# A change to a kernel

A Trainium2 kernel in raw Bass. Each change is traced through the code before it is run; then its result is given, and at the end why.

## The inputs

From the reference program:

~~~python
D_MODEL = 1024
BATCH = 1
SEQ = 512
DEPTH = 2
HEAD_DIM = 64
N_TOK_HEADS = 12
TOK_W = N_TOK_HEADS * HEAD_DIM
N_MEM_HEADS = 4
MEM_W = N_MEM_HEADS * HEAD_DIM
MIX_W = TOK_W + MEM_W
N_MEM = 256
Q_BLOCK = 128
DECAY_LORA = 64
AAA_LORA = 64
GATE_LORA = 128
RWKV_SHIFT_W = 3 * TOK_W + DECAY_LORA + AAA_LORA + GATE_LORA
RWKV_IN_W = RWKV_SHIFT_W + MEM_W
FOX_IN_W = 4 * TOK_W + N_TOK_HEADS + MEM_W
N_EXPERTS = 64
TOP_K = 6
D_EXPERT = 256
D_SHARED = 256
ROUTED_SCALE = 2.5
EXPERT_BLOCK = 128
N_FOX_LAYERS = (DEPTH + 1) // 2
N_RWKV_LAYERS = DEPTH // 2
DEEPNORM_ALPHA = (2 * DEPTH) ** 0.25
DEEPNORM_BETA = (8 * DEPTH) ** -0.25
LN_EPS = 1e-5
GN_EPS = 64e-5
kernel_name = 'hybrid_fox_rwkv7_memxattn_moe_deepnorm'
~~~

The reference program's inputs, by name, type and shape:

~~~text
x: float32 [1, 512, 1024]
mem: float32 [1, 256, 1024]
mem_ln_g: float32 [1024]
mem_ln_b: float32 [1024]
w_mem_kv: float32 [1024, 512]
fox_w_in: float32 [1, 1024, 3340]
fox_b_f: float32 [1, 12]
rwkv_w_in: float32 [1, 1024, 2816]
rwkv_mu: float32 [1, 2560]
rwkv_w0: float32 [1, 768]
rwkv_w2: float32 [1, 64, 768]
rwkv_a0: float32 [1, 768]
rwkv_a2: float32 [1, 64, 768]
rwkv_g2: float32 [1, 128, 768]
rwkv_k_k: float32 [1, 768]
rwkv_k_a: float32 [1, 768]
rwkv_r_k: float32 [1, 12, 64]
rwkv_lnx_g: float32 [1, 768]
rwkv_lnx_b: float32 [1, 768]
w_out: float32 [2, 1024, 1024]
ln1_g: float32 [2, 1024]
ln1_b: float32 [2, 1024]
w_router: float32 [2, 1024, 64]
router_bias: float32 [2, 64]
w_exp_gate: float32 [2, 64, 1024, 256]
w_exp_up: float32 [2, 64, 1024, 256]
w_exp_down: float32 [2, 64, 256, 1024]
w_sh_gate: float32 [2, 1024, 256]
w_sh_up: float32 [2, 1024, 256]
w_sh_down: float32 [2, 256, 1024]
ln2_g: float32 [2, 1024]
ln2_b: float32 [2, 1024]
~~~

## The kernel

This version passes the check below. Parts that the changes do not touch are left out, as marked.

~~~python
from contextlib import ExitStack
import numpy as np
import concourse.bass as bass
from concourse import mybir
F32, BF16, F16, I32, U32 = mybir.dt.float32, mybir.dt.bfloat16, mybir.dt.float16, mybir.dt.int32, mybir.dt.uint32
ALU, ACT, AX = mybir.AluOpType, mybir.ActivationFunctionType, mybir.AxisListType
P = 128
D = 1024
T = 512
NT = T // P
KD = D // P
DEPTH = 2
HD = 64
NH = 12
NMH = 4
TOKW = NH * HD
MEMW = NMH * HD
NMEM = 256
E = 64
# ... lines 20 to 31 left out
BY_VECTOR = 2
BY_TENSOR = TOPK - BY_VECTOR
FIXED = 4
ROUNDS = 5
HALF = (PAIRS - 2) // ROUNDS // 2
ROUTED_SCALE = 2.5
ALPHA = (2 * DEPTH) ** 0.25
LN_EPS = 1e-5
# ... lines 40 to 45 stand in the diff
    def __init__(self, eng, sem, start=0):
        self.eng, self.sem, self.n = eng, sem, start
    def inc(self, ins):
        ins.then_inc(self.sem, 1)
        self.n = self.n + 1
        return ins
    def __call__(self, ins):
        self.inc(ins)
        self.eng.wait_ge(self.sem, self.n)
# ... lines 55 to 58 left out
    def sem(self, name):
        self.sems.append(self.nc.alloc_semaphore(name=name))
        return self.sems[-1]
# ... lines 62 to 69 left out
def constants(K, scope):
    nc = K.nc
    def sb(name, shape, dt=F32):
        return scope.enter_context(nc.sbuf_tensor(name, shape, dt))
    K.ident = sb("ident", [P, P])
    K.before = sb("before", [P, P], BF16)
    K.ident16 = sb("ident16", [P, P], BF16)
    K.causal = sb("causal", [P, P], BF16)
    K.upto = sb("upto_f32", [P, P])
    K.ones = sb("ones_f32", [P, P])
    K.heads = sb("heads", [P, P])
    K.masks4 = sb("masks4", [P, 4 * P], BF16)
    K.level = sb("level", [P, 7, P], BF16)
    K.blocks = sb("blocks", [P, P // BW, BW], BF16)
    K.ones16 = sb("ones16", [P, P], BF16)
    K.iota_e = sb("iota_e", [P, E])
    K.iota_s = sb("iota_s", [P, LEVELS, 2, SLOTS], F16)
    K.even = sb("even", [P, MAX_PASSES // 2])
    K.iota_j = sb("iota_j", [P, TOPK])
    K.levels = sb("levels", [P, EXTRA])
    K.rev_e = sb("rev_e", [P, E])
    K.rev_col = sb("rev_col", [P, 1])
    K.rank_at = sb("rank_at", [P, E])
    K.is_sorted = sb("is_sorted", [P, 1])
    K.fixed_rank = sb("fixed_rank", [P, 1])
    K.e_col16 = sb("e_col16", [P, 1], BF16)
    K.slot_cols = sb("slot_cols", [P, NT, PAIRS, 4], BF16)
    K.rank = sb("rank", [P, NT, E])
    K.gates = sb("gates", [P, NT, TOPK])
    K.plan_pair = sb("plan_pair", [1, MAX_PASSES + 4], I32)
    K.plan_level = sb("plan_level", [1, MAX_PASSES + 4], I32)
    K.plan_slot = sb("plan_slot", [1, MAX_PASSES + 4], I32)
    K.plan_turn = sb("plan_turn", [1, MAX_PASSES + 4], I32)
    K.plan_end = sb("plan_end", [1, PAIRS], I32)
    K.plan_turns = sb("plan_turns", [1, 1], I32)
    K.plan_expert = sb("plan_expert", [1, E], I32)
    scratch = sb("iota_scratch", [P, T // 2], I32)
    K.constants_made = scope.enter_context(nc.semaphore("constants_made"))
    ranked = K.rank_at[:, 4:E].rearrange("p (i j k) -> p i j k", i=ROUNDS, k=2)
    def make(pool):
        step = Chain(pool, K.constants_made)
        step.inc(pool.memset(K.ident[:], 0.0))
        step.inc(pool.memset(K.before[:], 1.0))
        step.inc(pool.memset(K.ones16[:], 1.0))
        step.inc(pool.memset(K.ident16[:], 0.0))
        step.inc(pool.memset(K.causal[:], 0.0))
        step.inc(pool.memset(K.upto[:], 1.0))
        step.inc(pool.memset(K.ones[:], 1.0))
        step.inc(pool.memset(K.rank[:], -1.0))
        step(pool.memset(K.slot_cols[:], 0.0))
        step.inc(pool.affine_select(out=K.ident[:], in_=K.ident[:], compare_op=ALU.not_equal, fill=1.0, base=0,
                                    pattern=[[-1, P]], channel_multiplier=1))
        K.ident_made = step.n
        step.inc(pool.affine_select(out=K.ident16[:], in_=K.ident16[:], compare_op=ALU.not_equal, fill=1.0, base=0,
                                    pattern=[[-1, P]], channel_multiplier=1))
        step.inc(pool.affine_select(out=K.causal[:], in_=K.causal[:], compare_op=ALU.is_ge, fill=-1e30, base=0,
                                    pattern=[[-1, P]], channel_multiplier=1))
        step.inc(pool.affine_select(out=K.upto[:], in_=K.upto[:], compare_op=ALU.is_ge, fill=0.0, base=0,
                                    pattern=[[1, P]], channel_multiplier=-1))
        step.inc(pool.affine_select(out=K.before[:], in_=K.before[:], compare_op=ALU.is_ge, fill=0.0, base=-1,
                                    pattern=[[1, P]], channel_multiplier=-1))
        for dst, pattern, base, mult in (
# ... lines 132 to 139 left out
            n = int(np.prod(dst.shape[1:]))
            made = scratch[:, 0:n]
            step(pool.iota(made, pattern=pattern, base=base, channel_multiplier=mult))
            if len(dst.shape) == 3:
                made = made.rearrange("p (l s) -> p l s", l=dst.shape[1])
            elif len(dst.shape) == 4:
                made = made.rearrange("p (i j k) -> p i j k", i=dst.shape[1], k=dst.shape[3])
            step(pool.tensor_copy(dst, made))
# ... lines 148 to 162 left out
        for lv in range(6, -1, -1):
            below = K.level[:, lv - 1, :] if lv else K.ident[:]
            step(pool.tensor_tensor(K.level[:, lv, :], K.level[:, lv, :], below, ALU.subtract))
# ... lines 166 to 171 left out
        K.all_made = step.n
    return make
class FirstPass:
    def __init__(self, K, L, scope):
        def sb(name, shape, dt):
            return scope.enter_context(K.nc.sbuf_tensor(f"first_{name}{L}", shape, dt, side="right"))
        def sem(name):
            return scope.enter_context(K.nc.semaphore(f"first_{name}{L}"))
        self.K = K
# ... lines 181 to 187 left out
        K = self.K
# ... lines 189 to 208 left out
        K = self.K
# ... lines 210 to 216 left out
class SharedExpert:
    def __init__(self, K, L):
# ... lines 219 to 221 left out
        self.src = K.in_["w_sh_down"][L].rearrange("(j p) d -> p j d", p=P)
# ... lines 223 to 228 left out
        self.loaded = scope.enter_context(K.nc.semaphore(f"w_shd{L}_loaded"))
# ... lines 230 to 233 left out
    def load_down(self, eng, room):
        self.w = room.rearrange("p (j d) -> p j d", j=2)
        eng.dma_start(self.w, self.src).then_inc(self.loaded, 16)
def routed_experts_tables(K, L, shared):
    nc, X, XT, ident = K.nc, K.X, K.XT, K.ident
    B = K.banks
    with Phase(nc) as scope:
        def sb(name, shape, dt=F32):
            return scope.enter_context(nc.sbuf_tensor(f"{name}{L}", shape, dt))
        def sem(name):
            return scope.sem(f"route{L}_{name}")
# ... lines 245 to 282 left out
        with nc.Block() as block:
# ... lines 284 to 344 left out
            def _(act):
                act.activation(negexp[:], B[2][:, 0:NT * E].rearrange("p (t e) -> p t e", t=NT), ACT.Exp, scale=-1.0).then_inc(negexp_done, 1)
                for j in range(2):
                    act.wait_ge(sh_gu, j + 1)
                    act.activation(sh_e[:, j, :], B[j][:], ACT.Sigmoid).then_inc(sh_exp, 1)
            @block.vector
            def _(dve):
# ... lines 352 to 391 left out
                at = B[4][:, 0:NT * E].rearrange("p (t e) -> p t e", t=NT)
# ... lines 393 to 440 left out
def load_expert(K, sp, L, e, slot, a, m, third=None):
    name = ("w_exp_gate", "w_exp_up", "w_exp_down")[m]
    src = K.in_[name].rearrange("l e r c -> (l e) r c")[bass.ds(L * E + e, 1)]
    src = src.rearrange("e (p k) f -> p (e k f)", p=P)
    sp.dma_start(third[m][a] if slot == 2 else K.W[:, slot, a, m, :], src).then_inc((K.w_gate, K.w_up, K.w_dn)[m][slot], 16)
def expert_loop(K, L, shared, out=None, next_weights=None):
    nc, B, ident = K.nc, K.banks, K.ident
    with Phase(nc) as scope:
        def sb(name, shape, dt=F32):
            return scope.enter_context(nc.sbuf_tensor(f"{name}{L}", shape, dt))
        def sem(name):
            return scope.sem(f"experts{L}_{name}")
# ... lines 453 to 535 left out
        def keep_xt(eng, s, n, half):
            eng.wait_ge(x_turned, 2 * n + 1 + half)
            dst = xt_room[:, (2 + s) * D + half * 512:(2 + s) * D + half * 512 + 512]
# ... lines 539 to 571 left out
        def down(pe, n, turn, w):
# ... lines 573 to 576 left out
            for half in range(2):
                for j in range(2):
                    for a in range(2):
                        at = j * D + half * 512
# ... lines 581 to 583 left out
        def keep_y(eng, s, n, half):
            wait_from(eng, stored[s], through(n - 2, s))
            eng.wait_ge(down_done, 2 * n + 1 + half)
            dst = y[s][:, half * 512:half * 512 + 512]
            if half == 0:
                eng.activation(dst, B[5][:], ACT.Copy).then_inc(y_a, 1)
            else:
                eng.tensor_copy(dst, B[6][:]).then_inc(y_d, 1)
# ... lines 592 to 726 left out
class Combination:
    def __init__(self, K, L, scope, shared, out, next_weights, room):
        def sem(name):
            return scope.sem(f"combine{L}_{name}")
        self.K, self.shared, self.out, self.next_weights = K, shared, out, next_weights
# ... lines 732 to 748 left out
        K, ln = self.K, self.ln
# ... lines 750 to 758 left out
    def products(self, pe):
        B, shared = self.K.banks, self.shared
        pe.wait_ge(shared.loaded, 16)
# ... lines 762 to 784 left out
    def sums(self, dve):
        K, X, B = self.K, self.K.X, self.K.banks
        step = Chain(dve, self.added)
# ... lines 788 to 803 left out
    def scale(self, act):
        K = self.K
        for t in range(NT):
            for j in range(BY_TENSOR):
                act.activation(self.diagonal[:, t, j, :], K.ident[:], ACT.Copy,
                               scale=K.gates[:, t, BY_VECTOR + j:BY_VECTOR + j + 1]).then_inc(self.diagonals, 1)
# ... lines 810 to 815 left out
class LayerNorm:
    def __init__(self, K, scope, name, g, b, room=None):
        nc = K.nc
        self.src = (g, b)
# ... lines 820 to 827 left out
        self.loaded = scope.sem(f"{name}_loaded")
# ... lines 829 to 832 left out
    def load(self, eng):
        for dst, src in zip((self.g, self.b), self.src):
            eng.dma_start(dst[:], src.broadcast_to([P, D])).then_inc(self.loaded, 16)
    def normalize(self, dve, x, t):
        step = Chain(dve, self.steps, t * 3)
# ... lines 838 to 842 left out
        if t == 0:
            dve.wait_ge(self.loaded, 32)
        ins = dve.scalar_tensor_tensor(x, x, self.mv[:, 0:1], self.g[:], ALU.subtract, ALU.mult)
# ... lines 846 to 853 left out
class TileTurner:
    def __init__(self, K, scope, name, banks):
        self.K, self.banks = K, banks
# ... lines 857 to 859 left out
    def turn(self, pe, ln, t):
# ... lines 861 to 863 left out
        for half in range(2):
            bank = self.banks[2 * t + half]
            for q in range(4):
                last = pe.transpose(bank[:, q * P:(q + 1) * P], self.K.Xk[:, t, 4 * half + q, :], self.K.ident[:])
            last.then_inc(self.turned, 1)
    def parts(self, t, half):
        dst = self.K.XT[:, 4 * half:4 * half + 4, t * P:(t + 1) * P]
        return dst, self.banks[2 * t + half][:].rearrange("p (q t) -> p q t", q=4)
    def copy(self, act, t):
        for half in range(2 if t < NT - 1 else 1):
            act.wait_ge(self.turned, 2 * t + half + 1)
            act.activation(*self.parts(t, half), ACT.Copy).then_inc(self.by_act, 1)
# ... lines 876 to 882 left out
class Turner:
    def __init__(self, K, scope, name, src, dst, n_tiles, n_blocks=KD, n_banks=4):
        self.n_banks = n_banks
        self.K, self.dst, self.n_tiles, self.n_blocks, self.src = K, dst, n_tiles, n_blocks, src
# ... lines 887 to 889 left out
    def turn(self, pe):
        for k in range(self.n_blocks):
            if k >= 4:
                pe.wait_ge(self.by_dve if k % 2 else self.by_act, (k - 4) // 2 + 1)
            for t in range(self.n_tiles):
                last = pe.transpose(self.K.banks[k % self.n_banks][:, t * P:(t + 1) * P], self.src[:, t, k, :], self.K.ident[:])
            last.then_inc(self.turned, 1)
    def turn_by_tiles(self, pe, tile_loaded):
        for t in range(self.n_tiles):
            pe.wait_ge(tile_loaded[t], 16)
            for k in range(self.n_blocks):
                ins = pe.transpose(self.K.banks[k][:, t * P:(t + 1) * P], self.src[:, t, k, :], self.K.ident[:])
                if t == self.n_tiles - 1:
                    ins.then_inc(self.turned, 1)
    def copy_even(self, act):
        for k in range(0, self.n_blocks, 2):
            act.wait_ge(self.turned, k + 1)
            act.activation(self.dst[:, k, :], self.K.banks[k % self.n_banks][:, 0:self.n_tiles * P], ACT.Copy).then_inc(self.by_act, 1)
    def copy_odd(self, dve):
        for k in range(1, self.n_blocks, 2):
            dve.wait_ge(self.turned, k + 1)
            dve.tensor_copy(self.dst[:, k, :], self.K.banks[k % self.n_banks][:, 0:self.n_tiles * P]).then_inc(self.by_dve, 1)
    def await_block(self, eng, k):
        eng.wait_ge(self.by_dve if k % 2 else self.by_act, k // 2 + 1)
    def await_all(self, eng):
        eng.wait_ge(self.by_act, self.n_blocks // 2)
        eng.wait_ge(self.by_dve, self.n_blocks // 2)
WC = 256
def fox_layer(K, L, j, make_constants):
    nc, B, arena = K.nc, K.banks, K.arena
    at = [0]
    def carve(parts, shape):
        n = int(np.prod(shape))
        view = arena[0:parts, at[0]:at[0] + n]
        at[0] += n
        return view.rearrange("p (a b) -> p a b", a=shape[0])
    qT = carve(P, (NH // 2, T))
    kT = carve(P, (NH // 2, T))
    v = carve(P, (NT, TOKW))
    sgT = carve(P, (TOKW // P, T))
    qmT = carve(P, (NMH // 2, T))
# ... lines 931 to 937 stand in the diff
    MT = room[:, NM * D:NM * D + KD * NMEM].rearrange("p (k t) -> p k t", k=KD)
    w_in = K.in_["fox_w_in"][j].rearrange("(p k) n -> p k n", k=KD)
    mem_room = ExitStack()
    K.k_memT = mem_room.enter_context(nc.sbuf_tensor("k_memT", [P, NMH // 2, NMEM], F32, side="right"))
    c_parts = mem_room.enter_context(nc.sbuf_tensor("c_parts", [P, NH // 2, T], BF16, side="right"))
    K.v_mem = mem_room.enter_context(nc.sbuf_tensor("v_mem", [P, NMEM // P, MEMW], F32, side="right"))
    with Phase(nc) as scope:
        def sb(name, shape, dt=F32):
# ... lines 946 to 952 stand in the diff
        fl = room[0:NH, NM * D:NM * D + T]
        cT = sb("foxcT", [NH, T])
        chunks = [("q", c) for c in range(3)] + [("k", c) for c in range(3)] + [("v", c) for c in range(3)] \
            + [("g", c) for c in range(3)] + [("m", 0)]
        first_col = {"q": 0, "k": TOKW, "v": 2 * TOKW, "g": 3 * TOKW, "m": 4 * TOKW + NH}
        turner = Turner(K, scope, "fox_turn", K.X[:].rearrange("p t (q k) -> p t k q", k=KD), K.XT, NT, n_banks=KD)
        x_loaded = [sem(f"x_loaded{t}") for t in range(NT)]
        loaded = [sem(f"loaded{s}") for s in range(NB)]
        loaded_f, made, kept_a, kept_d = sem("loaded_f"), sem("made"), sem("kept_a"), sem("kept_d")
        f_made, f_steps, f_act, c_kept, c_moved = (sem(n) for n in ("f_made", "f_steps", "f_act", "c_kept", "c_moved"))
        ones_row = sem("ones_row")
        part = [sb(f"fox_part{i}", [NH, T], BF16) for i in range(3)]
        ln = LayerNorm(K, scope, "mem_ln", K.in_["mem_ln_g"].rearrange("(a d) -> a d", a=1),
                       K.in_["mem_ln_b"].rearrange("(a d) -> a d", a=1))
        mem_turner = Turner(K, scope, "mem_turn", M.rearrange("p t (q k) -> p t k q", k=KD), MT, NM)
# ... lines 968 to 973 stand in the diff
                for t in range(NT):
                    sp.dma_start(K.X[:, t, :], K.in_["x"][0, t * P:(t + 1) * P, :]).then_inc(x_loaded[t], 16)
                sp.dma_start(wf[:], w_in[:, :, 4 * TOKW:4 * TOKW + NH]).then_inc(loaded_f, 16)
                sp.dma_start(bf[:], K.in_["fox_b_f"][j].rearrange("(h a) -> h a", a=1)).then_inc(loaded_f, 16)
                for n, (kind, c) in enumerate(chunks):
                    if n == 1:
                        sp.dma_start(M, K.in_["mem"][0].rearrange("(t p) d -> p t d", p=P)).then_inc(loaded_mem, 16)
                        ln.load(sp)
                    if n == NB:
                        sp.dma_start(w_mem, K.in_["w_mem_kv"].rearrange("(p k) n -> p k n", k=KD)).then_inc(loaded_kv, 16)
# ... lines 984 to 990 stand in the diff
                sp.wait_ge(ones_row, 1)
                for i in range(3):
                    for e in range(2):
                        sp.dma_start(c_parts[HD * e + i:HD * e + i + 1].rearrange("p h t -> p (h t)"), part[i][e:NH:2, :]).then_inc(c_moved, 16)
                sp.wait_ge(c_moved, 16 * 6)
            @block.gpsimd
            def _(pool):
# ... lines 998 to 1005 stand in the diff
                for k in range(KD):
                    turner.await_block(pe, k)
                    last = pe.matmul(B[0][0:NH, :], wf[:, k, :], K.XT[:, k, :], start=(k == 0), stop=(k == KD - 1))
                last.then_inc(f_made, 1)
                for n, (kind, c) in enumerate(chunks):
                    if kind in "KV":
                        pe.wait_ge(loaded_kv, 16)
# ... lines 1013 to 1022 stand in the diff
                                                 start=(k == 0), stop=(k == KD - 1))
                        elif kind == "V":
# ... lines 1025 to 1031 stand in the diff
                        else:
                            for t in range(2):
                                for k in range(KD):
                                    tt = 2 * o + t
                                    last = pe.matmul(bank[:, t * WC:(t + 1) * WC], K.XT[:, k, tt * P:(tt + 1) * P], wc[n % NB][:, k, :],
# ... lines 1037 to 1075 stand in the diff
                        act.wait_ge(f_steps, 2)
                        act.activation(cT[:], cT[:], ACT.Exp, scale=-1.0).then_inc(f_act, 1)
# ... lines 1078 to 1093 stand in the diff
                        dve.wait_ge(f_made, 1)
                        step(dve.tensor_scalar(fl, B[0][0:NH, :], bf[:], None, ALU.add))
                        step(dve.scalar_tensor_tensor(cT[:], fl, -1.0, fl, ALU.mult, ALU.max))
                        dve.wait_ge(f_act, 1)
                        step(dve.tensor_scalar_add(cT[:], cT[:], 1.0))
                        dve.wait_ge(f_act, 2)
                        step(dve.scalar_tensor_tensor(fl, fl, 0.0, cT[:], ALU.min, ALU.subtract))
                    if n == 2:
# ... lines 1102 to 1104 left out
                        step(dve.tensor_tensor(cT[:], cT[:], part[0][:], ALU.subtract))
                        step(dve.tensor_copy(part[1][:], cT[:]))
                        step(dve.tensor_tensor(cT[:], cT[:], part[1][:], ALU.subtract))
                        dve.tensor_copy(part[2][:], cT[:]).then_inc(c_kept, 1)
    pairs = [("tok", i) for i in range(NH // 2)] + [("mem", i) for i in range(NMH // 2)]
    with ExitStack() as scope:
        w_out = OutWeights(K, scope, L)
        with Phase(nc) as att_scope:
            att = attention(K, L, att_scope, pairs, dict(qT=qT, kT=kT, v=v, sgT=sgT, qmT=qmT, probT=probT, prob=prob, bias=c_parts), w_out)
# ... lines 1114 to 1133 left out
class BlockSolver:
    def __init__(self, K, sems, name, heads):
        self.K, self.heads, self.name = K, heads, name
        self.rows = (heads.stop - heads.start) * NT * BLOCKS
        self.stored, self.loaded, self.steps, self.solved = (
            sems.sem(f"solver_{x}{name}") for x in ("stored", "loaded", "steps", "solved"))
    def take_room(self, scope, n_room=None):
        def sb(n, size):
            return scope.enter_context(self.K.nc.sbuf_tensor(f"solver_{n}{self.name}", [P, size], F32, side="right"))
# ... lines 1143 to 1151 left out
    def load(self, sp):
        sp.wait_ge(self.stored, 16 * BLOCKS)
        sp.dma_start(self.n, self.K.blocks_in[self.heads].rearrange("h c b r k -> (h c b) r k")).then_inc(self.loaded, 16)
    def store(self, sp):
        sp.wait_ge(self.solved, 1)
        for i, h in enumerate(range(self.heads.start, self.heads.stop)):
            sp.dma_start(self.K.blocks_out[:, :, :, h, :].rearrange("c b r k -> (c b) r k"),
                         self.w[i * NT * BLOCKS:(i + 1) * NT * BLOCKS]).then_inc(self.K.solved_stored, 16)
    def solve(self, eng):
        step = Chain(eng, self.steps)
# ... lines 1162 to 1164 left out
        eng.wait_ge(self.loaded, 16)
        for t in range(BW - 1, 0, -1):
# ... lines 1167 to 1174 left out
            yield
class Bases:
    def __init__(self, K, R, sems):
        self.K, self.R = K, R
        self.loaded = [sems.sem(f"base_loaded{c}") for c in range(NT)]
        self.turned, self.made = sems.sem("base_turned"), sems.sem("base_made")
    def load(self, sp):
        sp.wait_ge(self.K.solved_stored, 16 * NH)
        for c in range(NT):
            sp.dma_start(self.K.XT[:, 0:GROUPS, c * P:(c + 1) * P],
                         self.K.blocks_out[c].rearrange("b r h k -> (b r) (h k)").rearrange("p (g x) -> p g x", g=GROUPS)).then_inc(self.loaded[c], 16)
    def turn(self, dve, c):
        dve.wait_ge(self.loaded[c], 16)
        for g in range(GROUPS):
            last = dve.transpose(self.K.XT[:, GROUPS + g, c * P:(c + 1) * P], self.K.XT[:, g, c * P:(c + 1) * P])
        last.then_inc(self.turned, 1)
    def expand(self, pool, n, c, g):
        wide = [P, GH, BLOCKS, BW]
        dst = self.R.Tm if n else self.R.W[:, (c % 2) * NH:(c % 2 + 1) * NH, :]
        src = self.K.XT[:, n * GROUPS + g, c * P:(c + 1) * P].rearrange("p (h k) -> p h k", h=GH)
        pool.tensor_tensor(dst[:, GH * g:GH * g + GH, :].rearrange("p h (b k) -> p h b k", b=BLOCKS), src.unsqueeze(2).to_broadcast(wide),
                           self.K.blocks[:].unsqueeze(1).to_broadcast(wide), ALU.mult).then_inc(self.made, 1)
def attention(K, L, scope, pairs, d, w_out, solvers=None, bases=None, first_chunk=None):
    nc, B = K.nc, K.banks
    def sb(nm, shape, dt=F32):
        return scope.enter_context(nc.sbuf_tensor(f"att{L}_{nm}", shape, dt))
    def sem(nm):
        return scope.sem(f"att{L}_{nm}")
    units = [(j, t, e) for j in range(len(pairs)) for t in range(NT) for e in range(2)]
    N, NP, PER = len(units), len(pairs), 2 * NT
    BUFS, AHEAD = 4, 3
    blocks = max(NT if kind == "tok" else NMEM // P for kind, i in pairs)
# ... lines 1207 to 1212 left out
    scored, maxed, exped, inverted, normed, turned, kept, weighed, out = (
        sem(n) for n in ("scored", "maxed", "exped", "inverted", "normed", "turned", "kept", "weighed", "out"))
    steps = sem("steps")
    def n_blocks(n):
        j, t, e = units[n]
        return t + 1 if pairs[j][0] == "tok" else NMEM // P
# ... lines 1219 to 1221 left out
    def sync(sp):
# ... lines 1223 to 1228 left out
        else:
            w_out.load(sp)
            sp.dma_start(K.k_kept, K.k_memT[:]).then_inc(K.mem_stored, 16)
            sp.dma_start(K.v_kept, K.v_mem[:]).then_inc(K.mem_stored, 16)
# ... lines 1233 to 1241 left out
    def tensor(pe):
        def scores(n):
            j, t, e = units[n]
            kind, i = pairs[j]
# ... lines 1246 to 1249 left out
            if kind == "tok":
# ... lines 1251 to 1255 left out
                for rows, bank in halves:
                    pe.matmul(bank[:, t * P:(t + 1) * P], K.ident16[:], K.causal[:], start=False, stop=True, skip_group_check=True).then_inc(scored, 1)
            else:
                for rows, bank in halves:
                    pe.matmul(bank[:, 0:w], d["qmT"][rows, i, t * P:(t + 1) * P], K.k_memT[rows, i, :], start=True, stop=True).then_inc(scored, 1)
        def turn(n):
            pe.wait_ge(normed, n + 1)
            if n >= 2:
                pe.wait_ge(kept, n - 1)
# ... lines 1265 to 1267 left out
        def weigh(j, b):
            kind, i = pairs[j]
            if b == 0:
                pe.wait_ge(kept, PER * (j + 1))
# ... lines 1272 to 1293 left out
        if first_chunk is not None:
            pe.wait_ge(kept, N)
            pe.wait_ge(out, NP)
            first_chunk.products(pe)
    def scalar(act):
        for n in range(N + AHEAD):
# ... lines 1300 to 1306 left out
            if solvers is not None and 1 <= n <= N:
# ... lines 1308 to 1310 left out
                act.activation(pr, pr, ACT.Copy, scale=inv[:, m % BUFS:m % BUFS + 1]).then_inc(normed, 1)
            if n >= AHEAD:
# ... lines 1313 to 1318 left out
                act.activation(probT[j % 2][:, e, 0:nb, t * P:(t + 1) * P],
                               B[4 + m % 2][:, 0:nb * P].rearrange("p (b q) -> p b q", b=nb), ACT.Copy).then_inc(kept, 1)
        if first_chunk is not None:
            first_chunk.keep(act)
    def vector(dve):
        step = Chain(dve, steps)
        def leave(j):
            kind, i = pairs[j]
            dve.wait_ge(weighed, j + 1)
            o = B[6 + j % 2][:]
            if kind == "tok":
                dve.tensor_tensor(K.XT[:, i, :], o, d["sgT"][:, i, :], ALU.mult).then_inc(out, 1)
            else:
                dve.tensor_copy(K.XT[:, TOKW // P + i, :], o).then_inc(out, 1)
        pieces = solvers[1].solve(dve) if solvers is not None else iter(())
        for n in range(N + 1):
# ... lines 1335 to 1355 left out
            j, at = divmod(n - AHEAD - 2 - NT, PER)
# ... lines 1357 to 1368 left out
class OutWeights:
    places = ()
    def __init__(self, K, scope, L):
        self.src = K.in_["w_out"][L].rearrange("(k p) n -> p k n", p=P)
        self.tile = scope.enter_context(K.nc.sbuf_tensor(f"w_out{L}", [P, KD, D], F32))
        self.loaded = scope.enter_context(K.nc.semaphore(f"w_out{L}_loaded"))
    def load(self, eng):
        eng.dma_start(self.tile[:], self.src).then_inc(self.loaded, 16)
    def part(self, k, n):
        return self.tile[:, k, n * 512:(n + 1) * 512]
class LateOutWeights:
    ORDER = (6, 7, 0, 1, 2, 3, 4, 5)
    BANKS = (0, 1, 2, 7, 5, 6, 3, 4)
    places = ((0, 1, 0), (0, 1, 1), (0, 1, 2), (1, 0, 1), (1, 0, 2))
    def __init__(self, K, scope, L, first_six, last_two):
        self.K = K
        self.src = K.in_["w_out"][L].rearrange("(k p) n -> p k n", p=P)
        self.first_six, self.last_two = first_six, last_two
        self.loaded = {k: scope.enter_context(K.nc.semaphore(f"w_out{L}_rows{k}_loaded")) for k in (6, 0, 2, 4)}
    def load_two(self, eng, k):
        room, at = (self.last_two, k - 6) if k >= 6 else (self.first_six, k)
        eng.dma_start(room[:, at:at + 2, :], self.src[:, k:k + 2, :]).then_inc(self.loaded[k], 16)
    def part(self, k, n):
        room, at = (self.last_two, k - 6) if k >= 6 else (self.first_six, k)
        return room[:, at, n * 512:(n + 1) * 512]
    def await_two(self, pe, k):
        pe.wait_ge(self.loaded[k], 16)
# ... lines 1396 to 1398 left out
def output_projection(K, L, w_out, shared, tiles_ready=0):
    nc, B, X = K.nc, K.banks, K.X
    with Phase(nc) as scope:
# ... lines 1402 to 1408 left out
        made, added = (scope.sem(f"outp{L}_{n}") for n in ("made", "added"))
        with nc.Block() as block:
            @block.sync
            def _(sp):
# ... lines 1413 to 1417 left out
                if later:
                    sp.wait_ge(made, 2 * (NT - tiles_ready))
# ... lines 1420 to 1425 left out
            def _(pe):
# ... lines 1427 to 1433 left out
                if tiles_ready:
                    for t in range(tiles_ready, NT):
                        for n in range(2):
                            for k in w_out.ORDER:
                                last = w_out.product(pe, t, n, k)
                            last.then_inc(made, 1)
# ... lines 1440 to 1468 left out
            def _(dve):
                for t in range(NT):
                    for n in range(2):
# ... lines 1472 to 1475 left out
                        bank = B[w_out.BANKS[i] if tiles_ready else 4 + i % 4]
# ... lines 1477 to 1486 left out
GROUPS, GH = 3, 4
def rwkv_layer(K, L, j, finish_last):
    nc, B, arena = K.nc, K.banks, K.arena
    at = [0]
    def carve(parts, shape, start=None):
        n = int(np.prod(shape))
        s = at[0] if start is None else start
        if start is None:
            at[0] += n
        return arena[0:parts, s:s + n].rearrange("p (a b) -> p a b", a=shape[0])
# ... lines 1497 to 1500 left out
    R.kT = carve(P, (TILES, T))
    R.V = carve(P, (NT, TOKW))
    rk_at = at[0]
    R.tiles = carve(P, (2 * TILES, T))
    qmT = carve(P, (NMH, T))[:, 0:NMH // 2]
# ... lines 1506 to 1514 left out
    with ExitStack() as outer:
        def sbo(name, shape, dt=F32):
            return outer.enter_context(nc.sbuf_tensor(f"rwkv_{name}", shape, dt))
# ... lines 1518 to 1522 left out
        with Phase(nc) as scope:
            def sb(name, shape, dt=F32):
                return scope.enter_context(nc.sbuf_tensor(f"rwkv_{name}", shape, dt))
# ... lines 1526 to 1528 left out
            K.k_memT = outer.enter_context(nc.sbuf_tensor("k_memT_back", [P, NMH // 2, NMEM], F32, side="right"))
            K.v_mem = outer.enter_context(nc.sbuf_tensor("v_mem_back", [P, NMEM // P, MEMW], F32, side="right"))
# ... lines 1531 to 1533 left out
        pairs = [("mem", i) for i in range(NMH // 2)]
# ... lines 1535 to 1544 left out
class RwkvWeights:
    def __init__(self, K, scope, R, j):
        flat, at = K.room_flat, [0]
        def carve(parts, n):
            at[0] += n
            return flat[0:parts, at[0] - n:at[0]]
        self.I, self.R, self.j = K.in_, R, j
        self.src = K.in_["rwkv_w_in"][j].rearrange("(p k) n -> p k n", k=KD)
# ... lines 1553 to 1555 left out
        self.loaded = [scope.sem(f"rin_loaded{s}") for s in range(WBUFS)]
# ... lines 1557 to 1561 left out
        I, j = self.I, self.j
# ... lines 1563 to 1568 left out
        for src, o in vectors:
# ... lines 1570 to 1572 left out
def rwkv_inputs(K, R, j, weights, qmT, solvers, sems):
    nc, B = K.nc, K.banks
    with ExitStack() as scope:
        def sb(name, shape, dt=F32):
            return scope.enter_context(nc.sbuf_tensor(f"rin_{name}", shape, dt))
        def sem(name):
            return sems.sem(f"rin_{name}")
        wc, loaded, small = weights.tiles, weights.loaded, weights.small
# ... lines 1581 to 1594 left out
        made, copied, mixed, steps, vec_t, vec_k, zeroed, bent, gated = (
            sem(n) for n in ("made", "copied", "mixed", "steps", "vec_t", "vec_k", "zeroed", "bent", "gated"))
# ... lines 1597 to 1615 left out
        with nc.Block() as block:
# ... lines 1617 to 1779 left out
            def _(dve):
                step = Chain(dve, steps)
                def mix(i):
                    dve.wait_ge(copied, i + 1)
                    hi, dst = h[i % 2], dests[i]
# ... lines 1785 to 1845 left out
def rwkv_chunks(K, R, j, bases, solvers, attend, w_out):
    nc, B = K.nc, K.banks
    with Phase(nc) as scope:
        def sb(name, shape, dt=F32):
            return scope.enter_context(nc.sbuf_tensor(f"rck_{name}", shape, dt))
        def sem(name):
            return scope.sem(f"rck_{name}")
        W = [R.W[:, s * NH:(s + 1) * NH, :] for s in range(2)]
        Tm, Xm, QT5, QT6 = R.Tm, R.Xm, R.QT5, R.QT6
        A = sb("A", [P, NH, 3 * P])
        loaded, base_made = sem("loaded"), bases.made
# ... lines 1857 to 1896 left out
        def l_products(pe, n):
# ... lines 1898 to 1901 left out
            for q0 in (0, 2):
                for h0 in range(l_banks[q0][1].start, l_banks[q0][1].stop, 2):
                    for e in range(2):
                        i, p = heads(h0 + e)
                        at = (h0 // 2) % 4
# ... lines 1907 to 1909 left out
        def a_products(pe, n, h0):
# ... lines 1911 to 1918 left out
            for part in range(2):
                for h in (h0, h0 + 1):
                    i, p = heads(h)
                    src, cols, ar = ((R.bT, slice(0, P), slice(P, 2 * P)), (R.kT, slice(P, 3 * P), slice(0, 2 * P)))[part]
# ... lines 1923 to 1945 left out
        def keep_l(dve, n):
            for q, (bank, hs) in enumerate(l_banks):
                dve.wait_ge(l_made, 2 * n + q // 2 + 1)
                nh = len(range(hs.start, hs.stop, 2))
                src = B[bank][:, 0:nh * P].rearrange("p (h t) -> p h t", h=nh)
# ... lines 1951 to 1971 left out
        first_chunk.keep = lambda act: keep_tokens(act, 0)
# ... lines 1973 to 1975 left out
        def carve(shape):
            n = int(np.prod(shape))
            room[0] += n
            return K.room_flat[:, room[0] - n:room[0]].rearrange("p (a b) -> p a b", a=shape[0])
# ... lines 1980 to 1983 left out
        S = [solvers[s].w_room[:, TILES * P:TILES * (P + HD)].rearrange("p (i d) -> p i d", i=TILES) for s in range(2)]
# ... lines 1985 to 1991 left out
        with nc.Block() as block:
# ... lines 1993 to 2267 left out
            def _(dve):
                def add_tw5(n, q):
                    hs = group(q // 2)
                    dst = (Tm if q % 2 == 0 else W[n % 2])[:, hs, :]
                    dve.wait_ge(tw_made, 2 * GROUPS * n + (q // 2) * 2 + 2)
                    dve.tensor_tensor(dst, dst, bank4(q % GROUPS), ALU.add).then_inc(tw_kept, 1)
                def add_w6(n, g):
                    dst = W[n % 2][:, group(g), :]
# ... lines 2276 to 2348 left out
def shared_state(nc, scope, ins):
    def sb(name, shape, dt=F32):
        return scope.enter_context(nc.sbuf_tensor(name, shape, dt))
    def sem(name):
        return scope.enter_context(nc.semaphore(name))
    K = Names()
    K.nc, K.in_ = nc, ins
    K.banks = [scope.enter_context(nc.psum_tensor(f"bank{i}", [P, 512], F32)) for i in range(8)]
    K.X = sb("X", [P, NT, D])
    K.XT = sb("XT", [P, KD, T])
    K.Xk = K.X[:].rearrange("p t (q k) -> p t k q", k=KD)
    K.W = sb("W", [P, 2, 2, 3, KD * FE])
    K.arena = K.W[:].rearrange("p a b c d -> p (a b c d)")
    K.room = sb("room", [P, 2, KD * FE])
    K.room_flat = K.room[:].rearrange("p a n -> p (a n)")
    K.k_kept = nc.dram_tensor("k_kept", [P, NMH // 2, NMEM], F32).ap()
    K.v_kept = nc.dram_tensor("v_kept", [P, NMEM // P, MEMW], F32).ap()
    K.mem_stored, K.mem_back = sem("mem_stored"), sem("mem_back")
    K.x_rows = nc.dram_tensor("x_rows", [T, D], F32).ap()
    K.y_rows = nc.dram_tensor("y_rows", [TOPK * T, D], F32).ap()
    K.blocks_in = nc.dram_tensor("blocks_in", [NH, NT, BLOCKS, BW, BW], F32).ap()
    K.blocks_out = nc.dram_tensor("blocks_out", [NT, BLOCKS, BW, NH, BW], F32).ap()
    K.solved_stored = sem("solved_stored")
    K.w_gate = [sem(f"w_gate{s}") for s in range(WSLOTS)]
    K.w_up = [sem(f"w_up{s}") for s in range(WSLOTS)]
    K.w_dn = [sem(f"w_dn{s}") for s in range(WSLOTS)]
    K.x_stored, K.out_stored = sem("x_stored"), sem("out_stored")
# ... lines 2376 to 2378 left out
        K = shared_state(nc, scope, ins)
# ... lines 2380 to 2408 left out
~~~

## The check

Each version is built for the chip and then run in the instruction-level simulator with its race detector on. The run must end, and the outputs must be finite and agree with the reference within bounds. A version can fail by a data race, a semaphore race, a deadlock, NaN or inf, wrong values, a read of memory that it has not written, or a refusal by the build. The simulator fills memory that was never written with NaN and refuses most reads of bytes that still belong to an earlier tile.

## Change 1, to the kernel above

~~~diff
--- before.py
+++ after.py
@@ -40,6 +40,8 @@
 BW = 32
 BLOCKS = P // BW
 GN_EPS = 64e-5
+HALF_K = KD // 2
+HALF_T = T // 2
 class Names:
     pass
 class Chain:
@@ -931,7 +933,8 @@
     probT = carve(P, (2 * NT, T)).rearrange("p (e b) t -> p e b t", e=2)
     w_mem = carve(P, (KD, 2 * MEMW))
     prob = [w_mem.rearrange("p k n -> p (k n)")[:, s * T:(s + 1) * T] for s in range(4)]
-    at[0] -= KD * 2 * MEMW
+    x_sums = carve(P, (3 * HALF_K, HALF_T))
+    at[0] -= 3 * HALF_K * HALF_T + KD * 2 * MEMW
     room = arena[:, at[0] - NT * D:at[0]]
     NM = NMEM // P
     M = room[:, 0:NM * D].rearrange("p (t d) -> p t d", t=NM)
@@ -946,7 +949,7 @@
             return scope.enter_context(nc.sbuf_tensor(name, shape, dt))
         def sem(name):
             return scope.sem(f"foxin_{name}")
-        NB = 4
+        NB = 3
         wc = [K.room[:, s, :].rearrange("p (k n) -> p k n", k=KD) if s < 2 else sb(f"foxw{s}", [P, KD, WC])[:] for s in range(NB)]
         wf = sb("foxwf", [P, KD, NH])
         bf = sb("foxbf", [NH, 1])
@@ -968,6 +971,23 @@
         loaded_mem, loaded_kv = sem("loaded_mem"), sem("loaded_kv")
         chunks += [("K", 0), ("V", 0)]
         MEM_AT = 8
+        more_x = sb("fox_more_x", [P, 2 * HALF_K, HALF_T])
+        sum_x = [x_sums[:, HALF_K * i:HALF_K * (i + 1), :] for i in range(3)] + [more_x[:, HALF_K * i:HALF_K * (i + 1), :] for i in range(2)]
+        sum_w = sb("fox_sum_w", [P, 5, HALF_K, P])
+        x_summed, w_summed, joins, seeded = sem("x_summed"), sem("w_summed"), sem("joins"), sem("seeded")
+        seven = [n for n, (kind, c) in enumerate(chunks) if kind in "qkgm" and n >= 2]
+        def made_by(n):
+            return sum(7 if i in seven else 2 for i in range(n))
+        def kept_by_act(n):
+            return sum(i not in seven for i in range(n))
+        def bank_of(n, o):
+            return B[4 * (1 - n % 2) + 2 + o]
+        def product_of(n, m):
+            return B[4 * (1 - n % 2) + m // 2][:, HALF_T * (m % 2):HALF_T * (m % 2 + 1)]
+        def x_part(k, t):
+            return K.XT[:, HALF_K * k:HALF_K * (k + 1), HALF_T * t:HALF_T * (t + 1)]
+        def w_part(n, o, k):
+            return wc[n % NB][:, HALF_K * k:HALF_K * (k + 1), o * P:(o + 1) * P]
         with nc.Block() as block:
             @block.sync
             def _(sp):
@@ -984,7 +1004,7 @@
                     if kind in "KV":
                         continue
                     if n >= NB:
-                        sp.wait_ge(made, 2 * (n - NB + 1))
+                        sp.wait_ge(made, made_by(n - NB + 1))
                     c0 = first_col[kind] + c * WC
                     sp.dma_start(wc[n % NB], w_in[:, :, c0:c0 + WC]).then_inc(loaded[n % NB], 16)
                 sp.wait_ge(c_kept, 1)
@@ -998,8 +1018,27 @@
                 make_constants(pool)
                 pool.memset(c_parts[:], 0.0).then_inc(ones_row, 1)
                 pool.wait_ge(ones_row, 1)
+                for i, n in enumerate(seven):
+                    pool.wait_ge(loaded[n % NB], 16 * (n // NB + 1))
+                    for q, (one, two, op) in enumerate((((1, 0), (1, 1), ALU.add), ((0, 0), (0, 1), ALU.add), ((0, 0), (1, 1), ALU.add),
+                                                        ((1, 0), (0, 0), ALU.subtract), ((0, 1), (1, 1), ALU.subtract))):
+                        if i:
+                            pool.wait_ge(made, made_by(seven[i - 1]) + q + 3)
+                        pool.tensor_tensor(sum_w[:, q], w_part(n, *one), w_part(n, *two), op).then_inc(w_summed, 1)
             @block.tensor
             def _(pe):
+                def seven_products(n):
+                    i = seven.index(n)
+                    pe.wait_ge(x_summed, 5)
+                    pe.wait_ge(f_steps, 1)
+                    pairs = ((w_part(n, 0, 0), sum_x[0]), (w_part(n, 1, 1), sum_x[1]), (sum_w[:, 0], x_part(0, 0)), (sum_w[:, 1], x_part(1, 1)),
+                             (sum_w[:, 2], sum_x[2]), (sum_w[:, 3], sum_x[3]), (sum_w[:, 4], sum_x[4]))
+                    for m, (w, x) in enumerate(pairs):
+                        if m >= 2:
+                            pe.wait_ge(w_summed, 5 * i + m - 1)
+                        for k in range(HALF_K):
+                            last = pe.matmul(product_of(n, m), w[:, k, :], x[:, k, :], start=(k == 0), stop=(k == HALF_K - 1))
+                        last.then_inc(made, 1)
                 pe.wait_ge(K.constants_made, K.ident_made)
                 turner.turn_by_tiles(pe, x_loaded)
                 pe.wait_ge(loaded_f, 32)
@@ -1013,10 +1052,16 @@
                         mem_turner.await_all(pe)
                     else:
                         pe.wait_ge(loaded[n % NB], 16 * (n // NB + 1))
+                    if n >= 2:
+                        pe.wait_ge(kept_a, kept_by_act(n - 1))
+                        pe.wait_ge(kept_d, n - 1)
+                    if n == MEM_AT + 1:
+                        mem_turner.await_all(pe)
+                    if n in seven:
+                        seven_products(n)
+                        continue
                     for o in range(2):
-                        bank = B[4 + (2 * n + o) % 4]
-                        if n >= 2:
-                            pe.wait_ge(kept_a if o == 0 else kept_d, n - 1)
+                        bank = bank_of(n, o)
                         if kind == "K":
                             for k in range(KD):
                                 last = pe.matmul(bank[:, 0:NMEM], w_mem[:, k, o * P:(o + 1) * P], MT[:, k, :],
@@ -1025,7 +1070,7 @@
                             for k in range(KD):
                                 last = pe.matmul(bank[:, 0:MEMW], MT[:, k, o * P:(o + 1) * P], w_mem[:, k, MEMW:2 * MEMW],
                                                  start=(k == 0), stop=(k == KD - 1))
-                        elif kind in "qkmg":
+                        elif kind == "q":
                             for k in range(KD):
                                 last = pe.matmul(bank[:], wc[n % NB][:, k, o * P:(o + 1) * P], K.XT[:, k, :],
                                                  start=(k == 0), stop=(k == KD - 1))
@@ -1037,39 +1082,64 @@
                                                      start=(k == 0), stop=(k == KD - 1))
                         last.then_inc(made, 1)
                     if n == MEM_AT:
+                        pe.wait_ge(kept_a, kept_by_act(n))
+                        pe.wait_ge(kept_d, n)
                         pe.wait_ge(ln.done, 2 * NM)
                         pe.wait_ge(c_kept, 1)
                         mem_turner.turn(pe)
-            def keep(eng, o, is_act, kept):
-                for n, (kind, c) in enumerate(chunks):
-                    eng.wait_ge(made, 2 * n + 1 + o)
-                    bank = B[4 + (2 * n + o) % 4]
-                    if kind in "qkm":
-                        dst = {"q": qT, "k": kT, "m": qmT}[kind]
-                        scale = 1.0 if kind == "k" else HD ** -0.5
-                        out = dst[:, 2 * c + o, :]
-                        last = eng.activation(out, bank[:], ACT.Copy, scale=scale) if is_act else eng.tensor_scalar_mul(out, bank[:], scale)
-                    elif kind == "K":
-                        out, src = K.k_memT[:, o, :], bank[:, 0:NMEM]
-                        last = eng.activation(out, src, ACT.Copy) if is_act else eng.tensor_copy(out, src)
-                    elif kind == "V":
-                        out, src = K.v_mem[:, o, :], bank[:, 0:MEMW]
-                        last = eng.activation(out, src, ACT.Copy) if is_act else eng.tensor_copy(out, src)
-                    elif kind == "g":
-                        dst = sgT[:, 2 * c + o, :]
-                        last = eng.activation(dst, bank[:], ACT.Sigmoid) if is_act else eng.tensor_copy(dst, bank[:])
-                    else:
-                        dst = v[:, 2 * o:2 * o + 2, c * WC:(c + 1) * WC]
-                        src = bank[:].rearrange("p (t c) -> p t c", t=2)
-                        last = eng.activation(dst, src, ACT.Copy) if is_act else eng.tensor_copy(dst, src)
-                    last.then_inc(kept, 1)
-                    yield n
+            def keep(eng, n, o, is_act, kept):
+                kind, c = chunks[n]
+                eng.wait_ge(made, made_by(n) + 1 + o)
+                bank = bank_of(n, o)
+                if kind == "q":
+                    out, src, scale = qT[:, 2 * c + o, :], bank[:], HD ** -0.5
+                elif kind == "K":
+                    out, src, scale = K.k_memT[:, o, :], bank[:, 0:NMEM], 1.0
+                elif kind == "V":
+                    out, src, scale = K.v_mem[:, o, :], bank[:, 0:MEMW], 1.0
+                else:
+                    out, src, scale = v[:, 2 * o:2 * o + 2, c * WC:(c + 1) * WC], bank[:].rearrange("p (t c) -> p t c", t=2), 1.0
+                last = eng.activation(out, src, ACT.Copy, scale=scale) if is_act else eng.tensor_scalar_mul(out, src, scale)
+                last.then_inc(kept, 1)
+            def joined(n):
+                kind, c = chunks[n]
+                return {"q": qT, "k": kT, "m": qmT, "g": sgT}[kind][:, 2 * c:2 * c + 2, :]
+            def quarters(n):
+                return [[joined(n)[:, o, HALF_T * t:HALF_T * (t + 1)] for t in range(2)] for o in range(2)]
+            def join(dve, step, n):
+                m3, m4, m2, m5, m1, m6, m7 = (product_of(n, m) for m in range(7))
+                (c11, c12), (c21, c22) = quarters(n)
+                dve.wait_ge(made, made_by(n) + 4)
+                seeds = 4 * seven.index(n)
+                dve.wait_ge(seeded, seeds + 2)
+                step.inc(dve.tensor_tensor(c12, c12, m5, ALU.add))
+                step.inc(dve.tensor_tensor(c21, c21, m4, ALU.add))
+                dve.wait_ge(seeded, seeds + 4)
+                step.inc(dve.tensor_tensor(c11, c11, m4, ALU.add))
+                step(dve.tensor_tensor(c22, c22, m1, ALU.add))
+                step.inc(dve.tensor_tensor(c11, c11, m5, ALU.subtract))
+                step(dve.tensor_tensor(c22, c22, m2, ALU.subtract))
+                dve.wait_ge(made, made_by(n + 1))
+                dve.tensor_tensor(c11, c11, m7, ALU.add)
+                dve.tensor_tensor(c22, c22, m3, ALU.add).then_inc(kept_d, 1)
+            def seed(act, n):
+                (c11, c12), (c21, c22) = quarters(n)
+                for out, m in ((c12, 0), (c21, 2), (c11, 4), (c22, 5)):
+                    act.wait_ge(made, made_by(n) + m - m % 2 + 2)
+                    act.activation(out, product_of(n, m), ACT.Copy).then_inc(seeded, 1)
             @block.scalar
             def _(act):
                 turner.copy_even(act)
                 for t in range(NM):
                     ln.root(act, t)
-                for n in keep(act, 0, True, kept_a):
+                for n, (kind, c) in enumerate(chunks):
+                    if n not in seven:
+                        keep(act, n, 0, True, kept_a)
+                    else:
+                        seed(act, n)
+                    if n in seven and kind != "k":
+                        act.wait_ge(kept_d, n + 1)
+                        act.activation(joined(n), joined(n), ACT.Sigmoid if kind == "g" else ACT.Copy, scale=1.0 if kind == "g" else HD ** -0.5)
                     if n == MEM_AT:
                         mem_turner.copy_even(act)
                     if n == 0:
@@ -1078,16 +1148,23 @@
                     if n == 1:
                         act.wait_ge(f_steps, 3)
                         act.activation(cT[:], cT[:], ACT.Ln).then_inc(f_act, 1)
-                act.wait_ge(kept_d, len(chunks))
-                act.activation(sgT[:, 1::2, :], sgT[:, 1::2, :], ACT.Sigmoid)
             @block.vector
             def _(dve):
                 step = Chain(dve, f_steps)
                 turner.copy_odd(dve)
+                turner.await_all(dve)
+                for i, (one, two, op) in enumerate((((0, 1), (1, 1), ALU.subtract), ((1, 0), (0, 0), ALU.subtract), ((0, 0), (1, 1), ALU.add),
+                                                    ((0, 0), (0, 1), ALU.add), ((1, 0), (1, 1), ALU.add))):
+                    dve.tensor_tensor(sum_x[i], x_part(*one), x_part(*two), op).then_inc(x_summed, 1)
                 dve.wait_ge(loaded_mem, 16)
                 for t in range(NM):
                     ln.normalize(dve, M[:, t, :], t)
-                for n in keep(dve, 1, False, kept_d):
+                join_step = Chain(dve, joins)
+                for n, (kind, c) in enumerate(chunks):
+                    if n in seven:
+                        join(dve, join_step, n)
+                    else:
+                        keep(dve, n, 1, False, kept_d)
                     if n == MEM_AT:
                         mem_turner.copy_odd(dve)
                     if n == 0:
~~~

### Trace

**Step 1. The hunks in order.**
- Header: `HALF_K` = 4 and `HALF_T` = 256.
- Arena: `x_sums` is carved after `w_mem`, and `at[0]` is put back.
- `NB` goes 4 → 3: weight slots, `loaded[s]`, and the `n == NB` trigger.
- New tiles `more_x` and `sum_w`; semaphores `x_summed`, `w_summed`, `joins`, `seeded`; index helpers.
- SP: the reload wait uses `made_by`.
- Pool: five weight sums per chunk in `seven`.
- PE: `seven_products`, a new bank map, new kept waits, waits around the memory turner.
- `keep` is rewritten; `join` (DVE) and `seed` (ACT) are added.
- ACT: scaling or sigmoid in place per chunk; the final sigmoid is removed.
- DVE: five activation sums, then `join` or `keep`.

**Step 2. Arena and space.** Carved elements: qT, kT, v, sgT 3072 each = 12288; qmT 1024 → 13312; probT 4096 → 17408; w_mem 4096 → 21504; x_sums 12·256 = 3072 → 24576. `K.W` holds 12·KD·FE. The view of `K.room[:, s, :]` as 8×256 makes KD·FE = 2048, hence 24576: an exact fit. `at[0]` returns to 17408, so `room` is still 13312..17408, clear of x_sums.
SBUF growth: −8192 (foxw3) + 8192 (more_x) + 10240 (sum_w) = +10240 bytes. Bytes per partition:
- X, XT, W, room: 16384+16384+98304+16384 = 147456.
- k_memT, c_parts, v_mem: 2048+6144+2048 = 10240.
- Phase: foxw2 8192, wf 384, bf 4, cT 2048, parts 3072, more_x 8192, sum_w 10240 = 32132. Norm g and b, if full fp32 rows, add 8192.
- Constants: those with printed sizes, plus PAIRS near 32, come to about 14100.

The total is near 212200, against the about 208 KiB that the Trainium skill's SBUF page gives as usable. Less than 1 KiB remains. Several constant sizes are in left-out lines, so this stays a small risk.

**Step 3. Counts.** Chunks: 0–2 q, 3–5 k, 6–8 v, 9–11 g, 12 m, 13 K, 14 V. `seven` = 2,3,4,5,9,10,11,12. `made_by`: 0,2,4,11,18,25,32,34,36,38,45,52,59,66,68,70. `kept_by_act(n)`: 2 for n=2..6, 3 at 7, 4 at 8, 5 at 9..13. `kept_d` rises once per chunk.

**Step 4. Is the algebra right?** Let A(o,k) be weight blocks and X(k,t) activation blocks. Products: 0 = A11(X12−X22) = M3; 1 = A22(X21−X11) = M4; 2 = (A21+A22)X11 = M2; 3 = (A11+A12)X22 = M5; 4 = (A11+A22)(X11+X22) = M1; 5 = (A21−A11)(X11+X12) = M6; 6 = (A12−A22)(X21+X22) = M7. The unpacking `m3, m4, m2, m5, m1, m6, m7` matches.
Seeds are c12=M3, c21=M2, c11=M1, c22=M6. After the join c12=M3+M5, c21=M2+M4, c11=M1+M4−M5+M7, c22=M6+M1−M2+M3. These are Strassen's formulas. q and m receive 1/8, k none, g the sigmoid, as before. Fp32 cancellation error is small, although later expert ranking is discrete.

**Step 5. Weight slots.** Chunk 2 uses slot 2; chunk 5 reloads it after `made` ≥ `made_by(3)` = 11, all of chunk 2's products. Could Pool still be reading? Product m waits `w_summed` ≥ 5i+m−1, so product 6 needs all five sums, and 11 implies that Pool finished. Last trip: chunk 12, slot 0, waits `made_by(10)` = 45. `loaded` needs 16·(n//3+1), matching load counts; the next load on that semaphore follows both readers. The `w_mem` load, now at n=3, targets its own range.

**Step 6. Reuse of `sum_w`.** For i=1 (chunk 3), Pool waits `made` ≥ 4+q+3. q=0 gives 7, which is product 2 of chunk 2, the reader of `sum_w[:, 0]`; q=4 gives 11, product 6. No cycle forms: Pool's `made` waits are only for products of the previous chunk in `seven`. Pool operands are fp32 in SBUF with shape [128,4,128], and no Pool sum reads another, so the skill's warning on Q7 cores does not bite.

**Step 7. Activation sums.** DVE's `turner.await_all(dve)` waits for both copiers, DVE's own copies included. Each sum increments `x_summed`, and PE waits for 5. All five slots are written before any read. SP issues the `mem` load at n=1 without needing `made`, so DVE's next wait clears.

**Step 8. Banks.** Even chunks own banks 4–7, odd ones 0–3. Chunk 0 uses 6,7 and chunk 1 uses 2,3, after PE awaited all turner blocks. Does chunk 3 overwrite the forget logits in bank 0? `pe.wait_ge(f_steps, 1)` follows DVE's read of it. Chunk 3 also waits `kept_a` ≥ 2 and `kept_d` ≥ 2.
A later trip, n=4: `kept_d` ≥ 3 means chunk 2 is joined. ACT's seeds add nothing to `kept_a`, but `join` waited for `seeds + 4` first, so ACT's reads of banks 4–6 are covered transitively.

**Step 9. Same-bank access inside a chunk.** Products 0,1 share a bank, 2,3 the next, 4,5 the third, 6 the fourth. Seed waits are made_by+2, +4, +6, +6, each after both products of the bank; a second `start` clears bits only after the first group has ended.
ACT against DVE: DVE reads the first two banks after `seeds + 2`, when ACT has left them; ACT may then be in the third. DVE enters the third (M1) only after `seeds + 4`. It reads the fourth after `made_by(n + 1)`. No pairing collides, and each DVE add has just one PSUM input.

**Step 10. DVE dependencies in `join`.** c11 += M4 is followed by a waited c22 += M1, whose count includes c11's increment. c11 −= M5, then a waited c22 −= M2, again covers both before the last adds. The final c11 add carries no increment, the following c22 add carries `kept_d`. The Trainium skill calls the VectorE queue strict FIFO, so the later completion covers it. ACT then waits `kept_d` ≥ n+1 before its in-place pass.

**Step 11. Memory turner.** After chunk 8, PE waits `kept_a` ≥ 4 and `kept_d` ≥ 8: chunk 7's banks 2,3 are read, and chunk 5's 0–3 long before. It transposes into 0–3 while chunk 8 sits in 6,7. Chunk 9 would reuse 0–3, and `if n == MEM_AT + 1: mem_turner.await_all(pe)` holds it. Both copiers run after their `keep` of chunk 8, which PE already finished. The `c_kept` wait still protects `fl`, aliased by MT.

**Step 12. Deadlock and the tail.** ACT's Exp and Ln follow its chunks 0 and 1, and DVE needs `f_act` 1 and 2 at those points. ACT's wait for `kept_d` ≥ 3 at chunk 2 comes after `seeded` is complete, so `join` can proceed. Chunk 13 (banks 2,3) waits `kept_d` ≥ 12; chunk 14 (6,7) waits 13. The removed sigmoid over odd rows is replaced by one over both rows of every g chunk. Its last writes end inside the same block, before attention begins.

**Step 13. Weighing.** No ordering or value fault appears. The riskiest new access is the reading of paired product banks by ACT and DVE together; `dve.wait_ge(seeded, seeds + 2)` and `dve.wait_ge(seeded, seeds + 4)` close it. What remains is the narrow SBUF margin with partly unseen constants, then rounding near expert ranking. The forecast is a pass.

Verdict before the run: it passes the check (chance of passing: 84 in 100).

### Result

The version passed the check. It also gave the right result on a Trainium2 chip.

## Why change 1 passed

A near version failed with a data race:

~~~text
PsumBankConflict: PSUM bank conflict (core 0): Activation READ(bank4) and the earlier PE WRITE(bank4) both use PSUM bank 4, partitions 0-31, and nothing orders them: the earlier instruction is PE instruction #80 and engine Activation is only synchronized with PE instructions through #76.
Prior Instruction I-468 :  PE Matmult out=[dt.float32@bank4_set+256:[[512, 128], [1, 256]]] in=[dt.float32@W_set+23296:[[24576, 128], [1, 256]], dt.float32@foxw2_set+1920:[[2048, 128], [1, 128]]] start_tensor_calc=False stop_tensor_calc=True tile_size=(128, 128) tile_position=(0, 0)  update:S[foxin_made]++1
[cut]
~~~

From that version to this one:

~~~diff
--- before.py
+++ after.py
@@ -1126,5 +1126,5 @@
                 (c11, c12), (c21, c22) = quarters(n)
                 for out, m in ((c12, 0), (c21, 2), (c11, 4), (c22, 5)):
-                    act.wait_ge(made, made_by(n) + m + 1)
+                    act.wait_ge(made, made_by(n) + m - m % 2 + 2)
                     act.activation(out, product_of(n, m), ACT.Copy).then_inc(seeded, 1)
             @block.scalar
~~~

The easiest place to break is `seed`, because the seven products of a chunk share four PSUM banks. `product_of` puts products 0 and 1 in the two halves of one bank, 2 and 3 in the next, 4 and 5 in the third.

The near version waited for `made_by(n) + m + 1`. With `n` = 2 and `m` = 0 that is 5, so only product 0 was sure to be finished when ACT read bank 4. PE could still be writing product 1.

The message names that pair. The write at `bank4_set+256` reads `W_set+23296`, the last slice of `sum_x[1]` (21504 + 1024 + 768), and `foxw2_set+1920`, the last slice of `w_part(2, 1, 1)`. That is product 1's last matmul. PE #80 lies four matmuls past #76, one product of `HALF_K` matmuls.

The present line, `made_by(n) + m - m % 2 + 2`, gives offsets 2, 4, 6, 6 for `m` = 0, 2, 4, 5, so each seed waits for both products of its bank. The old offsets were 1, 3, 5, 6; the seed of product 5 was already right.

The rule comes from the message and from the Trainium skill's page on PSUM: order two engines by bank and quadrant, not by address. The near version on a chip: not run.

The trace in hindsight. The forecast was right. Step 9 decided it: it recounted the seed waits as +2, +4, +6, +6, "each after both products of the bank". Step 13 named ACT against DVE as the riskiest access; the near run broke on ACT against PE, which step 9 had also closed.

Step 12 is false in "DVE needs `f_act` 1 and 2 at those points": DVE waits for both after its chunk 0. No cycle follows, since ACT's chunk 1 needs only `made` 3 from PE.

Step 2's total rested on left-out constant sizes; the pass settles that the tiles fit, and also the doubt about rounding near expert ranking for the tested inputs.

To carry over. When a change packs two matmul products into one PSUM bank and quadrant, check that each read by another engine waits for every product written there that does not itself wait for the read, not only for the product it reads.
